# A change to a kernel

A Trainium2 kernel in Tile. Each change is traced through the code before it is run; then its result is given, and at the end why.

## The inputs

From the reference program:

~~~python
D_MODEL = 1024
BATCH = 1
SEQ = 256
DEPTH = 2
N_MIXERS = 2
N_CONV_LAYERS = (DEPTH + 1) // 2
N_MLA_LAYERS = DEPTH // 2
N_DENSE_LAYERS = (DEPTH + 1) // 2
N_MOE_LAYERS = DEPTH // 2
CONV_WIDTH = 3
N_HEADS = 8
QK_NOPE_DIM = 128
QK_ROPE_DIM = 64
QK_HEAD_DIM = QK_NOPE_DIM + QK_ROPE_DIM
V_HEAD_DIM = 128
Q_LORA_RANK = 384
KV_LORA_RANK = 256
ROPE_THETA = 10000.0
Q_BLOCK = 128
D_FF_DENSE = 2816
N_EXPERTS = 8
TOP_K = 2
D_FF_EXPERT = 2048
EPS = 1e-6
DEPTH_2 = 1
HEAD_DIM = 64
A_Q_HEADS = 8
A_KV_HEADS = 2
A_GROUP = A_Q_HEADS // A_KV_HEADS
B_HEADS = 4
B_V_DIM = 2 * HEAD_DIM
A_Q = A_Q_HEADS * HEAD_DIM
A_KV = A_KV_HEADS * HEAD_DIM
B_QK = B_HEADS * 2 * HEAD_DIM
B_V = B_HEADS * B_V_DIM
MIX_WIDTH = A_Q + B_V
IN_WIDTH = A_Q + 2 * A_KV + 2 * B_QK + B_V
D_FF = 4 * D_MODEL
GRID_W = 64
REL_BUCKETS = 32
REL_MAX_DIST = 128
_drawn_inputs = setup_inputs
def setup_inputs(seed=0):
    out = dict(first_inputs(seed))
    for name, value in second_inputs(seed + 1).items():
        if name != "x":
            out[name + "_2"] = value
    return out
def setup_inputs(seed=0):
    import zlib
    import numpy as np
    out = dict(_drawn_inputs(seed))
    spreads = {}
    factors = {'mla_q_a_norm': 8.0,
     'mla_kv_a_norm': 5.695,
     'mla_q_norm': 8.0,
     'mla_k_norm': 7.214,
     'a_q_norm_g_2': 8.0,
     'a_k_norm_g_2': 8.0,
     'b_k_norm_g_2': 10.461,
     'lambda_q1_2': 8.717,
     'lambda_k2_2': 24.414,
     'b_q_norm_g_2': 2.696,
     'b_subln_g_2': 5.709,
     'mlp_norm_g_2': 2.717}
    for name, (base, spread) in spreads.items():
        noise = np.random.default_rng([zlib.crc32(name.encode()), seed]).standard_normal(out[name].shape)
        drawn = base * np.exp(spread * noise) if base else spread * noise
        out[name] = __import__('jax').numpy.asarray(drawn.astype(out[name].dtype))
    for name, factor in factors.items():
        out[name] = (out[name] * factor).astype(out[name].dtype)
    return out
~~~

## The kernel

This version passes the check below. Parts that the changes do not touch are left out, as marked.

~~~python
import math
from contextlib import ExitStack
import numpy as np
import concourse.bass as bass
import concourse.tile as tile
from concourse import mybir
from concourse._compat import with_exitstack
F32 = mybir.dt.float32
F32R = mybir.dt.float32r
BF16 = mybir.dt.bfloat16
I32 = mybir.dt.int32
AF = mybir.ActivationFunctionType
OP = mybir.AluOpType
AX = mybir.AxisListType
P = 128
T = 256
D = 1024
KD = D // P
EPS = 1e-6
NEG = float(np.finfo(np.float32).min)
H, NOPE, ROPE, QK, DV = 8, 128, 64, 192, 128
QL, KL = 384, 256
FF = 2816
E, FE = 8, 2048
FF2 = 4096
LAMBDA_INIT = 0.8 - 0.6 * math.exp(-0.3 * 0)
RAW_BUFS = 8
UNIT_BUFS = 4
AHEAD = 2
IN_ORDER = (512, 0, 768, 1280, 256, 1024, 1536, 1792, 2048)
OUT_ORDER = (0, 512, 256, 768)
@with_exitstack
def block_kernel(ctx: ExitStack, tc: tile.TileContext, i, out):
    nc = tc.nc
    const = ctx.enter_context(tc.tile_pool(name="const", bufs=1))
    small = ctx.enter_context(tc.tile_pool(name="small", bufs=2))
    raws = ctx.enter_context(tc.tile_pool(name="raws", bufs=RAW_BUFS))
    units = ctx.enter_context(tc.tile_pool(name="units", bufs=UNIT_BUFS))
    acts = ctx.enter_context(tc.tile_pool(name="acts", bufs=2))
    hts = ctx.enter_context(tc.tile_pool(name="hts", bufs=2))
    psum = ctx.enter_context(tc.tile_pool(name="psum", bufs=8, space=bass.MemoryType.PSUM))
    dram = ctx.enter_context(tc.tile_pool(name="dram", bufs=1, space=bass.MemoryType.DRAM))
    def bank(name="bank"):
        return psum.tile([P, 512], F32, tag="b", name=name)
    def mm(o, lhsT, rhs, start, stop):
        nc.tensor.matmul(o, lhsT, rhs, start=start, stop=stop)
    def blocks(n, width=P):
        return [slice(k * width, (k + 1) * width) for k in range(n)]
    x = const.tile([P, 2, D], F32, name="x")
    for t in range(2):
        nc.sync.dma_start(x[:, t], i["x"][0, t * P : (t + 1) * P, :])
    def load(src, a, b):
        t = raws.tile([P, 2048], F32, tag="raw", name="raw")
        v = t[:, : a * b].rearrange("p (a b) -> p a b", a=a)
        nc.sync.dma_start(v, src.rearrange("(a p) b -> p a b", p=P))
        return v
    def split(v):
        a, b = v.shape[1], v.shape[2]
        hi = units.tile([P, 1024], F32R, tag="hi", name="w_hi")
        lo = units.tile([P, 1024], F32R, tag="lo", name="w_lo")
        hv = hi[:, : a * b].rearrange("p (a b) -> p a b", a=a)
        lv = lo[:, : a * b].rearrange("p (a b) -> p a b", a=a)
        nc.scalar.copy(hv, v)
        nc.vector.tensor_tensor(lv, v, hv.bitcast(F32), op=OP.subtract)
        return hv, lv
    def rows_of(w, order=None):
        for c in order or range(0, w.shape[0], 256):
            v = load(w[c : c + 256, :], 2, D)
            for k in range(2):
                yield split(v[:, k : k + 1])
    def columns_of(w):
        for c in range(0, w.shape[1], 256):
            v = load(w[:, c : c + 256], KD, 256)
            for fs in blocks(2):
                yield split(v[:, :, fs])
    def widths(n):
        return [min(512, n - c) // P for c in range(0, n, 512)]
# ... lines 78 to 90 left out
    def weight_parts():
        w = i["conv_w_in"][0]
        upper = [columns_of(w[:, g * D : (g + 1) * D]) for g in (1, 2, 0)]
        for _ in range(0, KD, 2):
# ... lines 95 to 104 left out
        for p, (qs, ks) in enumerate(zip(blocks(4, 384), blocks(4, 512))):
# ... lines 106 to 113 left out
        for e in range(E):
            for cs in blocks(FE // 512, 512):
# ... lines 116 to 120 left out
                if lower is not None:
                    for _ in range(4):
                        yield next(lower)
                if cs.start == 0:
                    lower = rows_of(i["moe_w_down"][0][e])
        yield from lower
# ... lines 127 to 134 left out
    ready = []
    def get():
        while len(ready) <= AHEAD:
            ready.append(next(stream, None))
        return ready.pop(0)
    def hilo(hi, lo, src, scale=None):
        if scale is None:
            nc.scalar.copy(hi, src)
            nc.vector.tensor_tensor(lo, src, hi.bitcast(F32), op=OP.subtract)
        else:
            nc.scalar.activation(hi, src, AF.Copy, scale=scale)
            nc.vector.scalar_tensor_tensor(lo, src, scale, hi.bitcast(F32), op0=OP.mult, op1=OP.subtract)
    def mm3(o, a_hi, a_lo, w_hi, w_lo, start, stop):
        mm(o, a_hi, w_hi, start, False)
        mm(o, a_lo, w_hi, False, False)
        mm(o, a_hi, w_lo, False, stop)
    def proj_T(h):
        o = bank().rearrange("p (f t) -> p f t", f=2)
        for f in range(2):
            hi, lo = get()
            for k in range(KD):
                mm(o[:, f], hi[:, k], h[0][:, k], k == 0, False)
                mm(o[:, f], hi[:, k], h[1][:, k], False, False)
            for k in range(KD):
                mm(o[:, f], lo[:, k], h[0][:, k], False, k == KD - 1)
        return o
    def new_acc():
        return [[bank("acc") for _ in range(2)] for _ in range(2)]
    def down(acc, parts, first=False, last=False):
        def one(t, n, a, k, w, start, stop):
            ts, ns = slice(t * P, (t + 1) * P), slice(n * 512, (n + 1) * 512)
            mm3(acc[t][n], a[0][:, k, ts], a[1][:, k, ts], w[0][:, 0, ns], w[1][:, 0, ns], start, stop)
        plain = parts[:-2] if last else parts
        for a, k in plain:
            w = get()
            for t in range(2):
                for n in range(2):
                    one(t, n, a, k, w, first, False)
            first = False
        if last:
            ws = [get() for _ in range(2)]
            for t in range(2):
                for n in range(2):
                    for (a, k), w in zip(parts[-2:], ws):
                        one(t, n, a, k, w, False, w is ws[1])
    ident = const.tile([P, P], F32, name="ident")
    nc.gpsimd.memset(ident, 1.0)
    nc.gpsimd.affine_select(ident, ident, pattern=[[-1, P]], base=0, channel_multiplier=1,
                            compare_op=OP.is_equal, fill=0.0)
    mhalf = const.tile([P, 32], F32, name="mhalf")
    nc.vector.memset(mhalf, -0.5)
    def row_bcast(pool, src, n, name, **kw):
        t = pool.tile([P, n], F32, name=name, **kw)
        nc.scalar.dma_start(t, bass.AP(tensor=src.tensor, offset=src.offset, ap=[[0, P], [1, n]]))
        return t
    gain_rows = iter([i["norm_mix"][0], i["norm_ffn"][0], i["norm_mix"][1], i["norm_ffn"][1],
                      i["attn_norm_g_2"][0], i["mlp_norm_g_2"][0]])
    def next_gain():
        src = next(gain_rows, None)
        return None if src is None else row_bcast(acts, src, D, "gain", bufs=1)
    gain = [next_gain()]
    cols = const.tile([P, 64], F32, name="cols")
    col_of = {}
    def columns(pool):
        rows = pool.tile([P, P], F32, name="rows")
        nc.vector.memset(rows, 0.0)
        r = 0
        for name, src, n in (
            ("cw0", i["conv_w"][0, 0], 8), ("cw1", i["conv_w"][0, 1], 8), ("cw2", i["conv_w"][0, 2], 8),
            ("qa", i["mla_q_a_norm"][0], 3), ("kva", i["mla_kv_a_norm"][0], 2),
            ("gq", i["mla_q_norm"][0][0:NOPE], 1), ("gk", i["mla_k_norm"][0][0:NOPE], 1),
            ("sub", i["b_subln_g_2"][0], 1), ("bq", i["b_q_norm_g_2"][0], 1), ("bk", i["b_k_norm_g_2"][0], 1),
        ):
            if name in ("bq", "bk"):
                for s in blocks(2, 64):
                    nc.scalar.dma_start(rows[r : r + 1, s], src.rearrange("(r p) -> r p", r=1))
            else:
                nc.scalar.dma_start(rows[r : r + n, :], src.rearrange("(r p) -> r p", p=P))
            col_of[name] = (r, n)
            r += n
        b = bank()
        nc.tensor.transpose(b[:, :P], rows, ident)
        nc.vector.tensor_copy(cols, b[:, :64])
        nc.vector.tensor_tensor(col("gk"), col("gk"), col("gq"), op=OP.mult)
        nc.vector.tensor_tensor(col("bk"), col("bk"), col("bq"), op=OP.mult)
        nc.vector.tensor_scalar(col("sub"), col("sub"), 1.0 - LAMBDA_INIT, None, op0=OP.mult)
    def col(name):
        r0, n = col_of[name]
        return cols[:, r0 : r0 + n]
    def power(ms, m):
        rs = small.tile([P, 32], F32, name="rs")
        nc.gpsimd.tensor_tensor(rs[:, :m], ms, mhalf[:, :m], op=OP.pow)
        return rs[:, :m]
    def norm(acc=None):
        hi = hts.tile([P, KD, T], F32R, tag="hT_hi", name="hT_hi")
        lo = hts.tile([P, KD, T], F32R, tag="hT_lo", name="hT_lo")
        xn = acts.tile([P, 2, D], F32, tag="xn", name="xn", bufs=1)
        g = gain[0]
        rs = []
        for t in range(2):
            ss = small.tile([P, 2], F32, name="ss")
            for n, ns in enumerate(blocks(2, 512)):
                if acc is not None:
                    nc.vector.tensor_tensor(x[:, t, ns], x[:, t, ns], acc[t][n], op=OP.add)
                nc.scalar.activation(xn[:, t, ns], x[:, t, ns], AF.Square, accum_out=ss[:, n : n + 1])
            ms = small.tile([P, 1], F32, name="ms")
            nc.vector.tensor_scalar(ms, ss[:, 0:1], ss[:, 1:2], 1.0 / D, op0=OP.add, op1=OP.mult)
            nc.vector.tensor_scalar(ms, ms, EPS, None, op0=OP.add)
            rs.append(power(ms, 1))
        for t, ts in enumerate(blocks(2)):
            for n, ns in enumerate(blocks(2, 512)):
                nc.vector.scalar_tensor_tensor(xn[:, t, ns], x[:, t, ns], rs[t], g[:, ns], op0=OP.mult, op1=OP.mult)
                b = bank()
                v = b.rearrange("p (k t) -> p k t", k=4)
                for k, ks in enumerate(blocks(8)[4 * n : 4 * n + 4]):
                    nc.tensor.transpose(v[:, k], xn[:, t, ks], ident)
                hilo(hi[:, 4 * n : 4 * n + 4, ts], lo[:, 4 * n : 4 * n + 4, ts], v)
        gain[0] = next_gain()
        return (hi, lo), xn
    def transposed(src, n, g):
        hi = hts.tile([P, n, T], F32R, tag="hT_hi", name="hT_hi")
        lo = hts.tile([P, n, T], F32R, tag="hT_lo", name="hT_lo")
        for k0 in range(0, n, 2):
            v = bank().rearrange("p (k t) -> p k t", k=2)
            m = min(2, n - k0)
            for k in range(k0, k0 + m):
                for t, ts in enumerate(blocks(2)):
                    nc.tensor.transpose(v[:, k - k0, ts], src[:, t, k * P : (k + 1) * P], ident)
            for k in range(k0, k0 + m):
                hilo(hi[:, k], lo[:, k], v[:, k - k0], g[:, k : k + 1])
        return hi, lo
    mla_tab = const.tile([P, 2, 4, 64], F32, name="mla_tab")
    axial_tab = const.tile([P, 2, 4, 64], F32, name="axial_tab")
    causal = const.tile([P, 384], F32, name="causal")
    lam = const.tile([P, 2], F32, name="lam")
    nlam = const.tile([P, 1], F32, name="nlam")
    wide_d = dram.tile([P, 4, 512], F32, name="wide_d")
    def mla_tables(pool):
        invf = row_bcast(pool, i["c_invf"], 32, "invf")
        posi = pool.tile([P, 2], I32, name="posi")
# ... lines 275 to 277 left out
        posf = pool.tile([P, 2], F32, name="posf")
        nc.vector.tensor_copy(posf, posi)
        angles = pool.tile([P, 2, 2, 32], F32, name="angles")
# ... lines 281 to 283 left out
        turns = pool.tile([P, 2, 32], F32, name="turns")
        whole = pool.tile([P, 2, 32], I32, name="whole")
# ... lines 286 to 293 left out
        over = pool.tile([P, 2, 32], F32, name="over")
# ... lines 295 to 303 left out
        sines = pool.tile([P, 2, 2, 32], F32, name="sines")
        nc.scalar.activation(sines, angles, AF.Sin)
        sin, cos = sines[:, 0], sines[:, 1]
        nsin = pool.tile([P, 2, 32], F32, name="nsin")
# ... lines 308 to 317 left out
    def axial_tables(pool):
        axc = pool.tile([P, 2, 64], F32, name="axc")
        axs = pool.tile([P, 2, 64], F32, name="axs")
# ... lines 321 to 331 left out
    def bias_rows(pool):
        rb = pool.tile([32, 4], F32, name="rb")
        nc.scalar.dma_start(rb, i["rel_bias_2"])
        onehot = pool.tile([32, 512], F32, name="onehot")
        nc.scalar.dma_start(onehot, i["c_bucket"])
        wide = pool.tile([4, 512], F32, name="wide")
        b = bank()
        mm(b[:4], rb, onehot, True, True)
        nc.vector.tensor_copy(wide, b[:4])
        nc.scalar.dma_start(wide_d.rearrange("p h c -> h p c"), wide[:, None, :].to_broadcast([4, P, 512]))
    def lambda_sums(pool):
        lams = [row_bcast(pool, i[f"lambda_{n}_2"][0], 64, f"lam_{n}") for n in ("q1", "k1", "q2", "k2")]
        lj = pool.tile([P, 64], F32, name="lj")
        for s in range(2):
            nc.vector.scalar_tensor_tensor(lj, lams[2 * s], 1.0, lams[2 * s + 1], op0=OP.mult, op1=OP.mult,
                                           accum_out=lam[:, s : s + 1])
    def negated_lambda():
        nc.scalar.activation(lam, lam, AF.Exp)
        nc.vector.tensor_tensor(nlam, lam[:, 1:2], lam[:, 0:1], op=OP.subtract)
        nc.vector.tensor_scalar(nlam, nlam, -LAMBDA_INIT, None, op0=OP.add)
    with tc.tile_pool(name="conv", bufs=2) as cp, tc.tile_pool(name="tables", bufs=1) as tp:
        h, _ = norm()
        y = [hts.tile([P, KD, T], F32R, tag=f"hT_{s}", name=f"y_{s}") for s in ("hi", "lo")]
        for f0 in range(0, KD, 2):
            pc = proj_T(h)
            c_sb = cp.tile([P, 2, T], F32, name="c_sb")
# ... lines 358 to 361 left out
            v = cp.tile([P, 2, T + 2], F32, name="v")
            nc.vector.memset(v[:, :, 0:2], 0.0)
            nc.vector.tensor_tensor(v[:, :, 2:], c_sb, pu, op=OP.mult)
            cv = cp.tile([P, 2, T], F32, name="cv")
            for f in range(2):
                cw = [col(f"cw{k}")[:, f0 + f : f0 + f + 1] for k in range(3)]
                nc.vector.tensor_scalar(cv[:, f], v[:, f, 0:T], cw[0], None, op0=OP.mult)
                for k in (1, 2):
                    nc.vector.scalar_tensor_tensor(cv[:, f], v[:, f, k : k + T], cw[k], cv[:, f],
                                                   op0=OP.mult, op1=OP.add)
            pb = proj_T(h)
            yv = cp.tile([P, 2, T], F32, name="yv")
# ... lines 374 to 376 left out
        acc = new_acc()
        down(acc, [(y, k) for k in range(KD)], True, True)
    def ffn(n_ff, make):
        acc, waiting = None, []
        sizes = widths(n_ff)
        for n, size in enumerate(sizes + [0]):
            made = [make() for _ in range(size // 2)]
            if n:
                acc = acc or new_acc()
                down(acc, waiting, n == 1, n == len(sizes))
            waiting = [(a, k) for a in made for k in range(2)]
        return acc
    def new_parts(pool, shape):
        return [pool.tile(shape, F32R, name=f"a_{s}") for s in ("hi", "lo")]
    h, _ = norm(acc)
    with tc.tile_pool(name="parts0", bufs=4) as parts:
        def gated():
            pg = proj_T(h)
            sg = acts.tile([P, 2, T], F32, tag="sg", name="sg")
            nc.scalar.activation(sg, pg, AF.Silu)
            pu = proj_T(h)
            nc.vector.tensor_tensor(sg, sg, pu, op=OP.mult)
            a = new_parts(parts, [P, 2, T])
            hilo(a[0], a[1], sg)
            return a
        acc = ffn(FF, gated)
    h, _ = norm(acc)
    with tc.tile_pool(name="mla", bufs=1) as mp, tc.tile_pool(name="heads", bufs=2) as hp:
        negated_lambda()
        acc = new_acc()
        cut = ((0, QL), (QL, KL + ROPE))
        for k in range(0, KD, 2):
            ws = [get(), get()]
            for t, ts in enumerate(blocks(2)):
                for n, (c, width) in enumerate(cut):
                    cs = slice(c, c + width)
                    for j, w in enumerate(ws):
                        mm3(acc[t][n][:, :width], h[0][:, k + j, ts], h[1][:, k + j, ts], w[0][:, 0, cs], w[1][:, 0, cs],
                            k + j == 0, k + j == KD - 1)
        room = acts.tile([P, 2, D], F32, tag="xn", name="room", bufs=1)
        cq, ckv, junk = room[:, :, :QL], room[:, :, QL : QL + KL], room[:, :, QL + KL :]
        ss = mp.tile([P, 4], F32, name="ss4")
        ms = mp.tile([P, 4], F32, name="ms4")
        kr = mp.tile([P, 2, ROPE], F32, name="kr")
        ssr = mp.tile([P, 2], F32, name="ssr")
        for t in range(2):
            nc.scalar.activation(cq[:, t], acc[t][0][:, :QL], AF.Square, accum_out=ss[:, 2 * t : 2 * t + 1])
            nc.scalar.activation(ckv[:, t], acc[t][1][:, :KL], AF.Square, accum_out=ss[:, 2 * t + 1 : 2 * t + 2])
            nc.vector.tensor_scalar(ms[:, 2 * t : 2 * t + 1], ss[:, 2 * t : 2 * t + 1], 1.0 / QL, EPS,
                                    op0=OP.mult, op1=OP.add)
            nc.vector.tensor_scalar(ms[:, 2 * t + 1 : 2 * t + 2], ss[:, 2 * t + 1 : 2 * t + 2], 1.0 / KL, EPS,
                                    op0=OP.mult, op1=OP.add)
            rs = power(ms[:, 2 * t : 2 * t + 2], 2)
            nc.vector.tensor_scalar(cq[:, t], acc[t][0][:, :QL], rs[:, 0:1], None, op0=OP.mult)
# ... lines 431 to 434 left out
        for t in range(2):
            nc.scalar.activation(junk[:, t, :ROPE], kr[:, t], AF.Square, accum_out=ssr[:, t : t + 1])
        nc.vector.tensor_scalar(ssr, ssr, 1.0 / QK, EPS, op0=OP.mult, op1=OP.add)
        def rotate(dst, src, tab, n, tmp):
            a, b = (v[:, None, :].to_broadcast([P, n, 64]) for v in tab)
            nc.vector.tensor_tensor(tmp, src, a, op=OP.mult)
            nc.vector.tensor_tensor(dst[:, :, 0:32], src[:, :, 32:64], b[:, :, 0:32], op=OP.mult)
            nc.vector.tensor_tensor(dst[:, :, 32:64], src[:, :, 0:32], b[:, :, 32:64], op=OP.mult)
            nc.gpsimd.tensor_tensor(dst, dst, tmp, op=OP.add)
        kr1 = mp.tile([P, 2, 1, ROPE], F32, name="kr1")
        krt = mp.tile([P, 1, ROPE], F32, name="krt")
        for t in range(2):
            rotate(kr1[:, t], kr[:, t, None, :], (mla_tab[:, t, 2], mla_tab[:, t, 3]), 1, krt)
        oT = [hts.tile([P, H, T], F32R, tag=f"hT_{s}", name=f"o_{s}") for s in ("hi", "lo")]
        def two_heads(p):
            wa, wb, wc = get(), get(), get()
            bq, bkv = [bank() for _ in range(2)], [bank() for _ in range(2)]
            for t, ts in enumerate(blocks(2)):
# ... lines 453 to 459 left out
            ss = hp.tile([P, 8], F32, name="ss8")
            junk = hp.tile([P, QK], F32, name="junk")
            for t in range(2):
                for hh in range(2):
                    c = 2 * t + hh
                    nc.scalar.activation(junk, qv[t][:, hh], AF.Square, accum_out=ss[:, c : c + 1])
                    nc.scalar.activation(junk[:, :NOPE], kv[t][:, hh, :NOPE], AF.Square, accum_out=ss[:, 4 + c : 5 + c])
            yield
            nc.vector.tensor_scalar(ss[:, 0:4], ss[:, 0:4], QK * EPS, None, op0=OP.add)
            for t in range(2):
                cs = slice(4 + 2 * t, 6 + 2 * t)
                nc.vector.tensor_scalar(ss[:, cs], ss[:, cs], 1.0 / QK, ssr[:, t : t + 1], op0=OP.mult, op1=OP.add)
            r = hp.tile([P, 8], F32, name="r8")
            nc.gpsimd.tensor_tensor(r, ss, mhalf[:, :8], op=OP.pow)
            q_sb = hp.tile([P, 2, 384], F32, name="q_sb")
            k_sb = hp.tile([P, 2, 384], F32, name="k_sb")
            v_sb = hp.tile([P, 2, 2, DV], F32, name="v_sb")
            tmp = hp.tile([P, 2, 2, ROPE], F32, name="tmp")
# ... lines 478 to 488 left out
            qT = hp.tile([P, 3, T], F32, name="qT")
            kT = hp.tile([P, 3, T], F32, name="kT")
# ... lines 491 to 503 left out
            for hh in range(2):
# ... lines 505 to 509 left out
                s = hp.tile([P, 384], F32, name="s", bufs=4)
                mx = hp.tile([P, 2], F32, name="mx", bufs=4)
                sm = hp.tile([P, 2], F32, name="sm", bufs=4)
# ... lines 513 to 527 left out
            for s, sm in probs:
# ... lines 529 to 531 left out
                pT = hp.tile([P, 384], F32, name="pT", bufs=4)
# ... lines 533 to 540 left out
        def advance(tasks):
            for task in list(tasks):
                if next(task, tasks) is tasks:
                    tasks.remove(task)
# ... lines 545 to 555 left out
        down(acc, [(oT, k) for k in range(4, 8)], False, True)
    with tc.tile_pool(name="moe", bufs=1) as ep, tc.tile_pool(name="parts1", bufs=3) as parts:
        slots = ep.tile([P, T], F32, name="slots")
        nc.gpsimd.iota(slots, pattern=[[1, T]], base=-4096, channel_multiplier=0, allow_small_or_imprecise_dtypes=True)
        pos = ep.tile([P, 2, E], F32, name="pos")
        gate = ep.tile([P, 2, E], F32, name="gate")
        most_i = ep.tile([P, 1], I32, name="most_i")
        h_hi = ep.tile([P, 2, D], F32R, name="h_hi")
        h_lo = ep.tile([P, 2, D], F32R, name="h_lo")
        with tc.tile_pool(name="route", bufs=1) as rp:
            wr = rp.tile([P, KD, E], F32, name="wr")
            nc.scalar.dma_start(wr, i["moe_router"][0].rearrange("(k p) e -> p k e", p=P))
            zero = rp.tile([P, 1, 1], F32, name="zero")
            nc.gpsimd.memset(zero, 0.0)
            wr_hi = rp.tile([P, KD, P], F32R, name="wr_hi")
            wr_lo = rp.tile([P, KD, P], F32R, name="wr_lo")
# ... lines 572 to 574 left out
            ones = rp.tile([P, P], BF16, name="ones")
            nc.gpsimd.memset(ones, 1.0)
            before = rp.tile([P, P], BF16, name="before")
            nc.gpsimd.affine_select(before, ones, pattern=[[1, P]], base=0, channel_multiplier=-1,
                                    compare_op=OP.is_gt, fill=0.0)
            lower = rp.tile([P, 2, E, E], F32, name="lower")
# ... lines 581 to 589 left out
            lT_sb = rp.tile([E, T], F32, name="lT_sb")
# ... lines 591 to 595 left out
            lg = rp.tile([P, 2, E], F32, name="lg")
            nc.vector.tensor_copy(lg, pl)
            gt = rp.tile([P, 2, E, E], F32, name="gt")
            eq = rp.tile([P, 2, E, E], F32, name="eq")
# ... lines 600 to 605 left out
            rank = rp.tile([P, 2, E], F32, name="rank")
            nc.vector.tensor_reduce(rank, gt, axis=AX.X, op=OP.add)
            sel = rp.tile([P, 2, E], F32, name="sel")
            nc.vector.tensor_scalar(sel, rank, 2.0, None, op0=OP.is_lt)
            selb = rp.tile([P, 2, E], BF16, name="selb")
# ... lines 611 to 618 left out
            most = rp.tile([P, 1], F32, name="most")
            nc.vector.tensor_reduce(most, pp[:, 2], axis=AX.X, op=OP.max)
            nc.vector.tensor_copy(most_i, most)
            def gates():
                mx = rp.tile([P, 2], F32, name="mxe")
                nc.vector.tensor_reduce(mx, lg, axis=AX.X, op=OP.max, negate=True)
                sm = rp.tile([P, 2, 2], F32, name="sme")
                for t in range(2):
                    nc.scalar.activation(gate[:, t], lg[:, t], AF.Exp, bias=mx[:, t : t + 1],
                                         accum_out=sm[:, 0, t : t + 1])
                nc.vector.reciprocal(sm[:, 0], sm[:, 0])
                for t in range(2):
                    nc.vector.scalar_tensor_tensor(gate[:, t], gate[:, t], sm[:, 0, t : t + 1], sel[:, t],
                                                   op0=OP.mult, op1=OP.mult)
                nc.vector.tensor_reduce(sm[:, 1], gate, axis=AX.X, op=OP.add)
                nc.vector.reciprocal(sm[:, 1], sm[:, 1])
                for t in range(2):
                    nc.vector.tensor_scalar(gate[:, t], gate[:, t], sm[:, 1, t : t + 1], None, op0=OP.mult)
            def choice(e0):
                pick = ep.tile([P, 2, 2, P], F32R, name="pick", bufs=2)
                for t in range(2):
                    nc.vector.tensor_tensor(pick[:, t], slots[:, None, :P].to_broadcast([P, 2, P]),
                                            pos[:, t, e0 : e0 + 2, None].to_broadcast([P, 2, P]), op=OP.is_equal)
                return pick
            pick = choice(0)
            nc.vector.tensor_tensor(h_lo, xn, h_hi.bitcast(F32), op=OP.subtract)
            gates()
        def gather(pick):
            hi = hts.tile([P, KD, T], F32R, tag="hT_hi", name="x_hi")
            lo = hts.tile([P, KD, T], F32R, tag="hT_lo", name="x_lo")
            for src, dst, copy in ((h_hi, hi, nc.scalar.copy), (h_lo, lo, nc.vector.tensor_copy)):
                for k0 in range(0, KD, 2):
                    v = bank().rearrange("p (k s) -> p k s", k=2)
                    for k in range(2):
                        ks = slice((k0 + k) * P, (k0 + k + 1) * P)
                        for t in range(2):
                            mm(v[:, k], src[:, t, ks], pick[:, t].rearrange("p e s -> p (e s)"), t == 0, t == 1)
                    copy(dst[:, k0 : k0 + 2], v)
            return hi, lo
        def placing(pick, e):
            put = ep.tile([P, T], F32R, name="put", bufs=2)
            gslot = ep.tile([P, 1], F32, name="gslot", bufs=2)
            b = bank()
            for t, ts in enumerate(blocks(2)):
                nc.tensor.transpose(b[:, ts], pick[:, t, e % 2].bitcast(F32), ident)
            for t in range(2):
                mm(b[:, T : T + 1], pick[:, t, e % 2].bitcast(F32), gate[:, t, e : e + 1], t == 0, t == 1)
            nc.scalar.copy(put, b[:, :T])
            nc.vector.tensor_copy(gslot, b[:, T : T + 1])
            return put, gslot
        def wide(xe):
            b = bank()
            for k0 in range(0, KD, 2):
                w = get()
                for k in range(2):
                    mm3(b, xe[0][:, k0 + k], xe[1][:, k0 + k], w[0][:, k], w[1][:, k], k0 + k == 0, k0 + k == KD - 1)
            return b
        def gated_y(place, yb):
            y = acts.tile([P, 2, D], F32R, tag="xn", name="y", bufs=1)
            for n, ns in enumerate(blocks(2, 512)):
                hilo(y[:, 0, ns], y[:, 1, ns], yb[n], place[1])
            return place[0], y
        def scatter(put, y):
            for n, ns in enumerate(blocks(2, 512)):
                for t, ts in enumerate(blocks(2)):
                    b = bank()
                    mm(b, put[:, ts], y[:, 0, ns], True, False)
                    mm(b, put[:, ts], y[:, 1, ns], False, True)
                    nc.vector.tensor_tensor(x[:, t, ns], x[:, t, ns], b, op=OP.add)
        NC = FE // 512
        pair = gather(pick)
        a = yb = place = done = None
        for g in range(E * NC + 1):
            e, c = divmod(g, NC)
            if g < E * NC:
                xe = [v[:, :, blocks(2)[e % 2]] for v in pair]
                if c == 0:
                    new_place = placing(pick, e)
                bg = wide(xe)
                sg = acts.tile([P, 512], F32, tag="sg", name="sg")
                nc.scalar.activation(sg, bg, AF.Silu)
                bu = wide(xe)
                nc.vector.tensor_tensor(sg, sg, bu, op=OP.mult)
            if done is not None:
                scatter(*done)
                done = None
            if g:
                c0 = (g - 1) % NC
                if c0 == 0:
                    yb = [bank("yb") for _ in range(2)]
                for k in range(4):
                    w = get()
                    for n, ns in enumerate(blocks(2, 512)):
                        mm3(yb[n], a[0][:, k], a[1][:, k], w[0][:, 0, ns], w[1][:, 0, ns],
                            c0 + k == 0, c0 == NC - 1 and k == 3)
                if c0 == NC - 1:
                    done = gated_y(place, yb)
            if g < E * NC:
                if c == 0:
                    place = new_place
                if c == NC - 1 and e % 2 == 1 and e + 1 < E:
                    pick = choice(e + 1)
                    pair = gather(pick)
                bt = bank()
                for fs in blocks(4):
                    nc.tensor.transpose(bt[:, fs], sg[:, fs], ident)
                a = new_parts(parts, [P, 4, P])
                hilo(a[0], a[1], bt.rearrange("p (f s) -> p f s", f=4))
        scatter(*done)
        wg_all, wu_all, wd_all = (i[f"moe_w_{n}"][0] for n in ("gate", "up", "down"))
        n_most = nc.values_load(most_i[0:1, 0:1], min_val=0, max_val=T)
        with tc.If(n_most > P), tc.tile_pool(name="rest", bufs=1) as rp:
            pick2 = rp.tile([P, 2, P], F32, name="pick2")
            put2 = rp.tile([P, T], F32, name="put2")
            g2 = rp.tile([P, 1], F32, name="g2")
            def streamed(src):
                w = rp.tile([P, 512], F32, name="w", bufs=2)
                nc.sync.dma_start(w, src)
                return w
            for e in range(E):
                for t in range(2):
                    nc.vector.tensor_tensor(pick2[:, t], slots[:, P:T], pos[:, t, e : e + 1].to_broadcast([P, P]),
                                            op=OP.is_equal)
                room = acts.tile([P, 2, D], F32, tag="xn", name="room", bufs=1)
                x2 = room[:, 0].rearrange("p (k s) -> p k s", k=KD)
                y2 = room[:, 1]
                b = bank()
                for t, ts in enumerate(blocks(2)):
                    nc.tensor.transpose(b[:, ts], pick2[:, t], ident)
                nc.vector.tensor_copy(put2, b[:, :T])
                b = bank()
                for t in range(2):
                    mm(b[:, 0:1], pick2[:, t], gate[:, t, e : e + 1], t == 0, t == 1)
                nc.vector.tensor_copy(g2, b[:, 0:1])
                for k0 in range(0, KD, 4):
                    v = bank().rearrange("p (k s) -> p k s", k=4)
                    for k in range(4):
                        ks = slice((k0 + k) * P, (k0 + k + 1) * P)
                        for t in range(2):
                            mm(v[:, k], h_hi[:, t, ks].bitcast(F32), pick2[:, t], t == 0, False)
                            mm(v[:, k], h_lo[:, t, ks].bitcast(F32), pick2[:, t], False, t == 1)
                    nc.vector.tensor_copy(x2[:, k0 : k0 + 4], v)
                yb = [bank("yb") for _ in range(2)]
                for c, cs in enumerate(blocks(NC, 512)):
                    both = []
                    for w_all in (wg_all, wu_all):
                        b = bank()
                        for k, ks in enumerate(blocks(KD)):
                            mm(b, x2[:, k], streamed(w_all[e][ks, cs]), k == 0, k == KD - 1)
                        both.append(b)
                    sg = acts.tile([P, 512], F32, tag="sg", name="sg")
                    nc.scalar.activation(sg, both[0], AF.Silu)
                    nc.vector.tensor_tensor(sg, sg, both[1], op=OP.mult)
                    bt = bank()
                    for fs in blocks(4):
                        nc.tensor.transpose(bt[:, fs], sg[:, fs], ident)
                    a2 = parts.tile([P, 4, P], F32, tag="a_hi", name="a2")
                    nc.vector.tensor_copy(a2, bt.rearrange("p (f s) -> p f s", f=4))
                    for f in range(4):
                        for n, ns in enumerate(blocks(2, 512)):
                            mm(yb[n], a2[:, f], streamed(wd_all[e][c * 512 + f * P : c * 512 + (f + 1) * P, ns]),
                               c + f == 0, c == NC - 1 and f == 3)
                for n, ns in enumerate(blocks(2, 512)):
                    nc.vector.tensor_scalar(y2[:, ns], yb[n], g2, None, op0=OP.mult)
                for t, ts in enumerate(blocks(2)):
                    for ns in blocks(2, 512):
                        b = bank()
                        mm(b, put2[:, ts], y2[:, ns], True, True)
                        nc.vector.tensor_tensor(x[:, t, ns], x[:, t, ns], b, op=OP.add)
    h, _ = norm()
    with tc.tile_pool(name="two", bufs=1) as bp, tc.tile_pool(name="heads2", bufs=2) as hp:
        bias = acts.tile([P, 2, 4, T], F32, tag="xn", name="bias", bufs=1)
        for t in range(2):
            nc.scalar.dma_start(
                bias[:, t],
                bass.AP(tensor=wide_d.tensor, offset=wide_d.offset + 255 - t * P, ap=[[2047, P], [512, 4], [1, T]]))
        aqT = bp.tile([P, 4, T], F32, name="aqT")
        akT = bp.tile([P, 2, T], F32, name="akT")
        bqT = bp.tile([P, 4, T], F32, name="bqT")
        bkT = bp.tile([P, 4, T], F32, name="bkT")
        va = bp.tile([P, 2, P], F32, name="va")
        vb = bp.tile([P, 2, 512], F32, name="vb")
        raq = bp.tile([P, 2, 2, 4], F32, name="raq")
        rbq = bp.tile([P, 2, 2, 4], F32, name="rbq")
        mT = [hts.tile([P, KD, T], F32R, tag=f"hT_{s}", name=f"m_{s}") for s in ("hi", "lo")]
        def columns_in():
            o = bank().rearrange("p (t c) -> p t c", t=2)
            ws = (get(), get())
            for t, ts in enumerate(blocks(2)):
                for k in range(KD):
                    w = ws[k // 4]
                    mm3(o[:, t], h[0][:, k, ts], h[1][:, k, ts], w[0][:, k % 4], w[1][:, k % 4], k == 0, k == KD - 1)
            return o
        def square_sums(v, n):
            sq = hp.tile([P, 2, n, 64], F32, name="sq", bufs=1)
            nc.scalar.activation(sq, v, AF.Square)
            ss = hp.tile([P, 2, n], F32, name="ss64")
            nc.vector.tensor_reduce(ss, sq, axis=AX.X, op=OP.add)
            return ss
        def power_of(dst, ss, a, b):
            nc.vector.tensor_scalar(ss, ss, a, b, op0=OP.mult, op1=OP.add)
            n = ss.shape[2]
            nc.gpsimd.tensor_tensor(dst, ss, mhalf[:, : 2 * n].rearrange("p (t h) -> p t h", t=2), op=OP.pow)
        def rotate2(dst, src, tab, n):
            tmp = hp.tile([P, 2, n, 64], F32, name="tmp2", bufs=1)
            for t in range(2):
                nc.vector.tensor_tensor(tmp[:, t], src[:, t], axial_tab[:, t, tab, None, :].to_broadcast([P, n, 64]),
                                        op=OP.mult)
                sv = axial_tab[:, t, tab + 1].rearrange("p (a s d) -> p a s d", a=2, s=2)
                dv, xv = (z[:, t].rearrange("p h (a s d) -> p h a s d", a=2, s=2) for z in (dst, src))
                for s in range(2):
                    nc.vector.tensor_tensor(dv[:, :, :, s], xv[:, :, :, 1 - s],
                                            sv[:, None, :, s].to_broadcast([P, n, 2, 16]), op=OP.mult)
            nc.gpsimd.tensor_tensor(dst, dst, tmp, op=OP.add)
        def turn(dst, y, copy):
            v = bank().rearrange("p (j t) -> p j t", j=2)
            for t, ts in enumerate(blocks(2)):
                for j in range(2):
                    nc.tensor.transpose(v[:, j, ts], y[:, t, j], ident)
            copy(dst, v)
        def keys_a():
# ... lines 840 to 844 left out
            rs = hp.tile([P, 2, 2], F32, name="rs2")
            power_of(rs, ss, 1.0 / 64, EPS)
            y = hp.tile([P, 2, 2, 64], F32, name="yk", bufs=1)
            rotate2(y, v, 2, 2)
            yd = hp.tile([P, 2, 2, 2, 64], F32, name="yd", bufs=1)
# ... lines 850 to 853 left out
        def queries_a(u):
            o = columns_in()
            v = o.rearrange("p t (h d) -> p t h d", h=4)
            ss = square_sums(v, 4)
            yield
            power_of(raq[:, u], ss, 1.0, 64 * EPS)
            y = hp.tile([P, 2, 4, 64], F32, name="yq")
            rotate2(y, v, 0, 4)
            yield
            turn(aqT[:, 2 * u : 2 * u + 2], y.rearrange("p t (j c) d -> p t j (c d)", j=2), nc.vector.tensor_copy)
        def queries_b(u):
            o = columns_in()
            v = o.rearrange("p t (h d) -> p t h d", h=4)
            ss = square_sums(v, 4)
            y = hp.tile([P, 2, 256], F32, name="yq")
            nc.scalar.copy(y, o)
            yield
            power_of(rbq[:, u], ss, 1.0, 64 * EPS)
            yield
            turn(bqT[:, 2 * u : 2 * u + 2], y.rearrange("p t (j c) -> p t j c", j=2), nc.vector.tensor_copy)
        def keys_b(u):
            o = columns_in()
            v = o.rearrange("p t (h d) -> p t h d", h=4)
            ss = square_sums(v, 4)
            yield
            rs = hp.tile([P, 2, 4], F32, name="rs4")
            power_of(rs, ss, 1.0 / 64, EPS)
            y = hp.tile([P, 2, 4, 64], F32, name="yq")
            nc.vector.tensor_tensor(y, v, rs[:, :, :, None].to_broadcast([P, 2, 4, 64]), op=OP.mult)
            yield
            turn(bkT[:, 2 * u : 2 * u + 2], y.rearrange("p t (j c) d -> p t j (c d)", j=2),
                 lambda d, s: nc.scalar.activation(d, s, AF.Copy, scale=col("bk")))
        def values_b(u):
            o = columns_in()
            nc.scalar.copy(vb[:, :, u * 256 : (u + 1) * 256], o)
            yield
        def scores(qT, kT, j, jk):
            res = [bank().rearrange("p (t k) -> p t k", t=2) for _ in range(2)]
            for t, ts in enumerate(blocks(2)):
                for c, rows in enumerate(blocks(2, 64)):
                    mm(res[c][:, t], qT[rows, j, ts], kT[rows, jk], True, True)
            return res
        def turned(s, copy):
            v = bank().rearrange("p (k q) -> p k q", k=2)
            for t, ts in enumerate(blocks(2)):
                for k, ks in enumerate(blocks(2)):
                    nc.tensor.transpose(v[:, k, ts], s[:, t, ks], ident)
            pT = hp.tile([P, 2, T], F32, name="pT", bufs=3)
            copy(pT, v)
            return pT
        def heads_a(j):
            probs = []
            for c, b in enumerate(scores(aqT, akT, j, j // 2)):
                s = hp.tile([P, 2, T], F32, name="s", bufs=5)
                rq = raq[:, j // 2, :, 2 * (j % 2) + c]
                mx = hp.tile([P, 2], F32, name="mx", bufs=4)
                nc.vector.tensor_reduce(mx, b, axis=AX.X, op=OP.max, negate=True)
                nc.vector.tensor_tensor(mx, mx, rq, op=OP.mult)
                sm = hp.tile([P, 2], F32, name="sm", bufs=4)
# ... lines 913 to 929 left out
        def heads_b(hh):
            probs = []
            for c, b in enumerate(scores(bqT, bkT, hh, hh)):
                s = hp.tile([P, 2, T], F32, name="s", bufs=5)
                rq = rbq[:, hh // 2, :, 2 * (hh % 2) + c]
                mx = hp.tile([P, 2], F32, name="mx", bufs=4)
                sm = hp.tile([P, 2], F32, name="sm", bufs=4)
# ... lines 937 to 959 left out
            ss = hp.tile([P, 2], F32, name="ssb")
            mb = hp.tile([P, 2, P], F32, name="mb")
# ... lines 962 to 964 left out
            rs = hp.tile([P, 2], F32, name="rsb")
# ... lines 966 to 972 left out
        at = {0: [keys_a()], 1: [queries_a(0)], 2: [queries_b(0)], 3: [keys_b(0), heads_a(0)],
              4: [queries_a(1), heads_a(1)], 5: [queries_b(1), heads_b(0)], 6: [keys_b(1), heads_b(1)],
              7: [values_b(0), heads_a(2)], 8: [values_b(1), heads_a(3), heads_b(2)], 9: [heads_b(3)]}
# ... lines 976 to 985 left out
        down(acc, [(mT, k) for k in (6, 7)], False, True)
    h, _ = norm(acc)
    with tc.tile_pool(name="parts2", bufs=4) as parts:
        def squared():
            pu = proj_T(h)
            r = acts.tile([P, 2, T], F32, tag="sg", name="sg")
            nc.scalar.activation(r, pu, AF.Relu)
            nc.vector.tensor_tensor(r, r, r, op=OP.mult)
            a = new_parts(parts, [P, 2, T])
            hilo(a[0], a[1], r)
            return a
        acc = ffn(FF2, squared)
    for t in range(2):
        for n, ns in enumerate(blocks(2, 512)):
# ... lines 1000 to 1019 left out
_INS = [
# ... lines 1021 to 1026 left out
def kernel(**inputs):
# ... lines 1028 to 1032 left out
    for name, a in given.items():
        arrays[f"in_{name}_dram"] = a
        aps[name] = nc.dram_tensor(f"in_{name}_dram", a.shape, mybir.dt.from_np(a.dtype), kind="ExternalInput").ap()
    out = nc.dram_tensor("out_0_dram", (1, T, D), F32, kind="ExternalOutput").ap()
# ... lines 1037 to 1041 left out
~~~

## The check

Each version is built for the chip and then run in the instruction-level simulator with its race detector on. The run must end, and the outputs must be finite and agree with the reference within bounds. A version can fail by a data race, a semaphore race, a deadlock, NaN or inf, wrong values, a read of memory that it has not written, or a refusal by the build. The simulator fills memory that was never written with NaN and refuses most reads of bytes that still belong to an earlier tile. Tile gives a tile its slot at its first write; tiles of one tag take their slots in the order in which the code first writes them, while other ready work may be reordered; a deadlock over slots is found when the kernel is built.

## Change 1, to the kernel above

~~~diff
--- before.py
+++ after.py
@@ -183,6 +183,8 @@
                             compare_op=OP.is_equal, fill=0.0)
     mhalf = const.tile([P, 32], F32, name="mhalf")
     nc.vector.memset(mhalf, -0.5)
+    warm = const.tile([P, 1], F32, name="warm")
+    nc.scalar.activation(warm, mhalf[:, 0:1], AF.Square)
     def row_bcast(pool, src, n, name, **kw):
         t = pool.tile([P, n], F32, name=name, **kw)
         nc.scalar.dma_start(t, bass.AP(tensor=src.tensor, offset=src.offset, ap=[[0, P], [1, n]]))
@@ -405,8 +407,8 @@
         negated_lambda()
         acc = new_acc()
         cut = ((0, QL), (QL, KL + ROPE))
-        for k in range(0, KD, 2):
-            ws = [get(), get()]
+        for k in range(0, KD, 4):
+            ws = [get() for _ in range(4)]
             for t, ts in enumerate(blocks(2)):
                 for n, (c, width) in enumerate(cut):
                     cs = slice(c, c + width)
@@ -686,10 +688,75 @@
                     mm(b, put[:, ts], y[:, 1, ns], False, True)
                     nc.vector.tensor_tensor(x[:, t, ns], x[:, t, ns], b, op=OP.add)
         NC = FE // 512
+        def the_rest():
+            wg_all, wu_all, wd_all = (i[f"moe_w_{n}"][0] for n in ("gate", "up", "down"))
+            n_most = nc.values_load(most_i[0:1, 0:1], min_val=0, max_val=T)
+            with tc.If(n_most > P), tc.tile_pool(name="rest", bufs=1) as rp:
+                pick2 = rp.tile([P, 2, P], F32, name="pick2")
+                put2 = rp.tile([P, T], F32, name="put2")
+                g2 = rp.tile([P, 1], F32, name="g2")
+                def streamed(src):
+                    w = rp.tile([P, 512], F32, name="w", bufs=2)
+                    nc.sync.dma_start(w, src)
+                    return w
+                for e in range(E):
+                    for t in range(2):
+                        nc.vector.tensor_tensor(pick2[:, t], slots[:, P:T], pos[:, t, e : e + 1].to_broadcast([P, P]),
+                                                op=OP.is_equal)
+                    room = acts.tile([P, 2, D], F32, tag="xn", name="room", bufs=1)
+                    x2 = room[:, 0].rearrange("p (k s) -> p k s", k=KD)
+                    y2 = room[:, 1]
+                    b = bank()
+                    for t, ts in enumerate(blocks(2)):
+                        nc.tensor.transpose(b[:, ts], pick2[:, t], ident)
+                    nc.vector.tensor_copy(put2, b[:, :T])
+                    b = bank()
+                    for t in range(2):
+                        mm(b[:, 0:1], pick2[:, t], gate[:, t, e : e + 1], t == 0, t == 1)
+                    nc.vector.tensor_copy(g2, b[:, 0:1])
+                    for k0 in range(0, KD, 4):
+                        v = bank().rearrange("p (k s) -> p k s", k=4)
+                        for k in range(4):
+                            ks = slice((k0 + k) * P, (k0 + k + 1) * P)
+                            for t in range(2):
+                                mm(v[:, k], h_hi[:, t, ks].bitcast(F32), pick2[:, t], t == 0, False)
+                                mm(v[:, k], h_lo[:, t, ks].bitcast(F32), pick2[:, t], False, t == 1)
+                        nc.vector.tensor_copy(x2[:, k0 : k0 + 4], v)
+                    yb = [bank("yb") for _ in range(2)]
+                    for c, cs in enumerate(blocks(NC, 512)):
+                        both = []
+                        for w_all in (wg_all, wu_all):
+                            b = bank()
+                            for k, ks in enumerate(blocks(KD)):
+                                mm(b, x2[:, k], streamed(w_all[e][ks, cs]), k == 0, k == KD - 1)
+                            both.append(b)
+                        sg = acts.tile([P, 512], F32, tag="sg", name="sg")
+                        nc.scalar.activation(sg, both[0], AF.Silu)
+                        nc.vector.tensor_tensor(sg, sg, both[1], op=OP.mult)
+                        bt = bank()
+                        for fs in blocks(4):
+                            nc.tensor.transpose(bt[:, fs], sg[:, fs], ident)
+                        a2 = parts.tile([P, 4, P], F32, tag="a_hi", name="a2")
+                        nc.vector.tensor_copy(a2, bt.rearrange("p (f s) -> p f s", f=4))
+                        for f in range(4):
+                            for n, ns in enumerate(blocks(2, 512)):
+                                mm(yb[n], a2[:, f], streamed(wd_all[e][c * 512 + f * P : c * 512 + (f + 1) * P, ns]),
+                                   c + f == 0, c == NC - 1 and f == 3)
+                    for n, ns in enumerate(blocks(2, 512)):
+                        nc.vector.tensor_scalar(y2[:, ns], yb[n], g2, None, op0=OP.mult)
+                    for t, ts in enumerate(blocks(2)):
+                        for ns in blocks(2, 512):
+                            b = bank()
+                            mm(b, put2[:, ts], y2[:, ns], True, True)
+                            nc.vector.tensor_tensor(x[:, t, ns], x[:, t, ns], b, op=OP.add)
         pair = gather(pick)
         a = yb = place = done = None
         for g in range(E * NC + 1):
             e, c = divmod(g, NC)
+            if (e, c) == (2, 1):
+                scatter(*done)
+                done = None
+                the_rest()
             if g < E * NC:
                 xe = [v[:, :, blocks(2)[e % 2]] for v in pair]
                 if c == 0:
@@ -725,66 +792,6 @@
                 a = new_parts(parts, [P, 4, P])
                 hilo(a[0], a[1], bt.rearrange("p (f s) -> p f s", f=4))
         scatter(*done)
-        wg_all, wu_all, wd_all = (i[f"moe_w_{n}"][0] for n in ("gate", "up", "down"))
-        n_most = nc.values_load(most_i[0:1, 0:1], min_val=0, max_val=T)
-        with tc.If(n_most > P), tc.tile_pool(name="rest", bufs=1) as rp:
-            pick2 = rp.tile([P, 2, P], F32, name="pick2")
-            put2 = rp.tile([P, T], F32, name="put2")
-            g2 = rp.tile([P, 1], F32, name="g2")
-            def streamed(src):
-                w = rp.tile([P, 512], F32, name="w", bufs=2)
-                nc.sync.dma_start(w, src)
-                return w
-            for e in range(E):
-                for t in range(2):
-                    nc.vector.tensor_tensor(pick2[:, t], slots[:, P:T], pos[:, t, e : e + 1].to_broadcast([P, P]),
-                                            op=OP.is_equal)
-                room = acts.tile([P, 2, D], F32, tag="xn", name="room", bufs=1)
-                x2 = room[:, 0].rearrange("p (k s) -> p k s", k=KD)
-                y2 = room[:, 1]
-                b = bank()
-                for t, ts in enumerate(blocks(2)):
-                    nc.tensor.transpose(b[:, ts], pick2[:, t], ident)
-                nc.vector.tensor_copy(put2, b[:, :T])
-                b = bank()
-                for t in range(2):
-                    mm(b[:, 0:1], pick2[:, t], gate[:, t, e : e + 1], t == 0, t == 1)
-                nc.vector.tensor_copy(g2, b[:, 0:1])
-                for k0 in range(0, KD, 4):
-                    v = bank().rearrange("p (k s) -> p k s", k=4)
-                    for k in range(4):
-                        ks = slice((k0 + k) * P, (k0 + k + 1) * P)
-                        for t in range(2):
-                            mm(v[:, k], h_hi[:, t, ks].bitcast(F32), pick2[:, t], t == 0, False)
-                            mm(v[:, k], h_lo[:, t, ks].bitcast(F32), pick2[:, t], False, t == 1)
-                    nc.vector.tensor_copy(x2[:, k0 : k0 + 4], v)
-                yb = [bank("yb") for _ in range(2)]
-                for c, cs in enumerate(blocks(NC, 512)):
-                    both = []
-                    for w_all in (wg_all, wu_all):
-                        b = bank()
-                        for k, ks in enumerate(blocks(KD)):
-                            mm(b, x2[:, k], streamed(w_all[e][ks, cs]), k == 0, k == KD - 1)
-                        both.append(b)
-                    sg = acts.tile([P, 512], F32, tag="sg", name="sg")
-                    nc.scalar.activation(sg, both[0], AF.Silu)
-                    nc.vector.tensor_tensor(sg, sg, both[1], op=OP.mult)
-                    bt = bank()
-                    for fs in blocks(4):
-                        nc.tensor.transpose(bt[:, fs], sg[:, fs], ident)
-                    a2 = parts.tile([P, 4, P], F32, tag="a_hi", name="a2")
-                    nc.vector.tensor_copy(a2, bt.rearrange("p (f s) -> p f s", f=4))
-                    for f in range(4):
-                        for n, ns in enumerate(blocks(2, 512)):
-                            mm(yb[n], a2[:, f], streamed(wd_all[e][c * 512 + f * P : c * 512 + (f + 1) * P, ns]),
-                               c + f == 0, c == NC - 1 and f == 3)
-                for n, ns in enumerate(blocks(2, 512)):
-                    nc.vector.tensor_scalar(y2[:, ns], yb[n], g2, None, op0=OP.mult)
-                for t, ts in enumerate(blocks(2)):
-                    for ns in blocks(2, 512):
-                        b = bank()
-                        mm(b, put2[:, ts], y2[:, ns], True, True)
-                        nc.vector.tensor_tensor(x[:, t, ns], x[:, t, ns], b, op=OP.add)
     h, _ = norm()
     with tc.tile_pool(name="two", bufs=1) as bp, tc.tile_pool(name="heads2", bufs=2) as hp:
         bias = acts.tile([P, 2, 4, T], F32, tag="xn", name="bias", bufs=1)
~~~

### Trace

1. The diff, hunk by hunk.
 - Hunk 1: adds a `const` tile `warm` [P,1] F32 and a ScalarE Square reading `mhalf[:, 0:1]`.
 - Hunk 2: the MLA down loop steps by 4 and takes four `get()` results per trip. Touches unit tags `hi` and `lo` (4 slots each) and the four `acc` banks.
 - Hunk 3: wraps the overflow block as `the_rest()` and calls it at `(e, c) == (2, 1)`, after an early `scatter(*done)`. Touches PSUM tag `b`, `acts` tags `xn` and `sg`, `parts` tag `a_hi`, pool `rest`, tile `x`, and the value loaded from `most_i`.
 - Hunk 4: removes the same block after the final `scatter(*done)`.

2. `nc.scalar.activation(warm, mhalf[:, 0:1], AF.Square)`. The operands are SBUF F32 [128,1], legal for ScalarE. The bytes of `mhalf` come from `nc.vector.memset(mhalf, -0.5)` two lines above, so Tile gives the read a wait on VectorE. Nothing reads `warm`, and the only other writers of `mhalf` would be later ones; none is printed. The next ScalarE work is the DMA issue in `row_bcast`, which shares no bytes with it. Growth is one padded column.

3. Hunk 2, indices. `KD` is 8, so k takes 0 and 4, and `enumerate(ws)` gives j = 0..3. `k + j` runs 0..3 and then 4..7. `start` is true only at 0, on the first matmul of each of `acc[0][0]`, `acc[0][1]`, `acc[1][0]`, `acc[1][1]`; `stop` only at 7. Each group has its own bank, so no `first_mm` clears another group's bits, the hazard that the Trainium skill's PSUM page describes. Units consumed: 2 × 4 = 8, as 4 × 2 before, so the stream stays aligned with later `get()` calls. The stream's MLA lines (`weight_parts`) are partly left out, but the count taken does not move.

4. Hunk 2, slots. Can holding four units with `AHEAD = 2` deadlock over `UNIT_BUFS = 4`? `get()` fills `ready` to three and pops one, so two units are already made on entry: call them u0 and u1.
 - Trip k=0: the four calls make u2, u3, u4, u5 and return u0..u3. The code writes u4 and u5 before it writes the matmuls that read u0..u3.
 - u0..u3 take the four slots. u4 must have a slot released by u0, whose last readers are the trip's matmuls.
 - Those matmuls need u0..u3, `h` and `acc`, and nothing of u4 or u5. First writes within the tag keep their order, but the matmuls are other ready work and may pass the blocked split. u4 and u5 then follow.
 - Trip k=4: it returns u4..u7 and makes u6..u9. u6 and u7 take the slots of u2 and u3 after trip 0's matmuls; u8 and u9 wait for u4 and u5. The trip needs only u4..u7, exactly four.
 There is no cycle.

5. Hunk 2, raws. A blocked split holds its raw tile, and later loads queue behind eight raw slots. No matmul of the trip needs a load later than u7's, and u7's raw tile is requested at most a few tiles after u4's. This does not close a cycle.

6. Hunk 3, is `done` set at g=9? `NC` is 4, so g=9 gives e=2, c=1.
 - g=8: e=2, c=0; `done` is None at its scatter test (expert 0's was scattered at g=5). Then c0 = 7 % 4 = 3, the last down chunk of expert 1, and `done = gated_y(place, yb)` runs with `place` still expert 1's, because `place = new_place` comes later in the body.
 - g=9: `scatter(*done)` has a tuple, and `done = None` keeps the later test from adding it twice.
 - g=32: e=8, c=0; expert 7's `done` is set and the scatter after the loop still takes it. Every expert is scattered once.

7. Names inside `the_rest`. `i`, `nc`, `slots`, `pos`, `gate`, `most_i`, `h_hi`, `h_lo`, `parts`, `acts`, `x`, `ident`, `NC` are bound before the call. `b`, `sg`, `yb`, `bt`, `e`, `c`, `rp` are local, so the outer `yb`, `e` and `c` are not overwritten. `gates()` writes `gate` and `most_i` is written before the route pool closes. `pos` has a left-out writer, but `choice(0)` already read it ahead of the loop.

8. What is live across the If at g=9? Instructions inside it cannot mix with those outside, so here any slot it needs must be freed by earlier code.
 - PSUM: the yb banks of expert 1 were read by `gated_y` at g=8; `bt` was read by `hilo`; the scatter's banks are read by its adds. None stays live. The If's own peak is two `yb`, two `both` and `bt`: five of eight.
 - `xn`, one slot: expert 1's `y` is last read by the scatter just before the call. The eight `room` tiles follow in turn, and the next `y` is written at g=12. Without the early scatter this would have been a cycle; `scatter(*done)` closes it.
 - `sg`: g=8's tile was read by the transposes.

9. `a_hi`, three slots: here a tile does stay live. At the end of g=8, `a = new_parts(parts, [P, 4, P])` is written, and its readers are the `mm3(yb[n], a[0]...` lines of g=9, after the If. Inside, `a2` is first written 8 × 4 = 32 times under this tag. g=7's tile was read at g=8, so two slots are free. The first `a2` takes one, the second the other, and the third takes the first's after that chunk's matmuls have read it. Slots come from a free pool, so a2 never needs the slot of `a`. A fixed rotation would have wanted it at the third write, but slot allocation is not by rotation.

10. Other tiles across the If: `pair` (tag `hT_hi`/`hT_lo`), `put`, `gslot` and `pick` keep their slots, since the block allocates none of those tags. The two ready units are already requested, and `streamed` has its own `w` tag with two buffers. Pool `rest` opens above the same pools as before, with all tags of `ep`, `parts` and `acts` already in use, so its space does not grow.

11. Values. The block adds into `x`, as every scatter does, and reads `h_hi`, `h_lo`, not `x`. Moving it earlier changes only the order of float additions. Adds to `x` are all VectorE and tracked by Tile. The waits of the removed block leave with it; `norm()` now follows the last scatter, which writes the final `x`.

12. Weighing. No fault was found that holds on any printed path. The riskiest new access is `a2 = parts.tile([P, 4, P], F32, tag="a_hi", name="a2")` while g=8's `a` waits for readers beyond the If; `parts1` with `bufs=3` leaves two free slots, which closes it. The next risk is four held units against four slots, closed by matmuls that need only those four. A deadlock would be the likeliest failure if the builder were stricter. The forecast is a pass.

Verdict before the run: it passes the check (chance of passing: 86 in 100).

### Result

The version deadlocked.

~~~text
DeadlockException: Deadlock detected!
Tile gain_12621 (needed by I-12622, InstDMACopy from kernel.py::190) is waiting for a slot of tag 'gain' (without tag= or offset=, a tile's tag is its name) of pool 'acts' (bufs=1); all of that tag's slots are held by gain_4143.
Tile pick_11209 (needed by I-11210, InstTensorTensor from kernel.py::642) is waiting for a slot of tag 'pick' (without tag= or offset=, a tile's tag is its name) of pool 'moe' (bufs=2); all of that tag's slots are held by pick_5425, pick_9924.
Tile w_hi_8902 (needed by I-8904, InstTensorCopy from kernel.py::63) is waiting for a slot of tag 'hi' of pool 'units' (bufs=4); all of that tag's slots are held by w_hi_5613, w_hi_5623, w_hi_8880, w_hi_8890.
Tile a2_5791 (needed by I-5677, BassTileConditionalBlock from kernel.py::694) is waiting for a slot of tag 'a_hi' of pool 'parts1' (bufs=3); only 1 of that tag's slots is held (by a_hi_5643), but this control-flow block can't start until as many are free as its body uses.
Tile raw_9095 (needed by I-9096, InstDMACopy from kernel.py::55) is waiting for a slot of tag 'raw' (without tag= or offset=, a tile's tag is its name) of pool 'raws' (bufs=8); all of that tag's slots are held by raw_8900, raw_8925, raw_8947, raw_8972, raw_8994, raw_9026, raw_9048, raw_9073.
If the tiles on a line above must be live at the same time, raise bufs= for their tag or give some of them another tag.
  line 1044, in kernel: with tile.TileContext(nc) as tc:
~~~

## Trying a fix

The line for `a2_5791` names the `BassTileConditionalBlock`: `a_hi` of `parts1` has 3 slots, one held by `a_hi_5643`, and the block starts only when as many are free as its body uses, so two are too few. The body writes `a2` 32 times under that tag. Change 1's `the_rest()` call at `(2, 1)` comes after g=8 writes `a`, whose `mm3(yb[n], a[0]...)` readers follow at g=9. They wait for the block and it waits for their slot. Step 9 counted two free slots as enough. The other lines (`gain`, `pick`, `hi`, `raw`) are likely work queued behind. A repair can keep `a2` out of a tag live across the If. A tag in `rest` does so at any `bufs`; raising `parts1`'s count could raise the body's use too.

~~~diff
--- before.py
+++ after.py
@@ -737,5 +737,5 @@
                         for fs in blocks(4):
                             nc.tensor.transpose(bt[:, fs], sg[:, fs], ident)
-                        a2 = parts.tile([P, 4, P], F32, tag="a_hi", name="a2")
+                        a2 = rp.tile([P, 4, P], F32, name="a2")
                         nc.vector.tensor_copy(a2, bt.rearrange("p (f s) -> p f s", f=4))
                         for f in range(4):
~~~

The block now asks nothing of `a_hi`, so g=8's `a` may stay live across it. Its remaining shared tags, `b`, `xn` and `sg`, have all earlier tiles read before the call. One `a2` slot serves the 32 tiles in turn, since each chunk's matmuls need no later tile. Pool `rest` grows by 2 KiB to about 8 KiB per partition, below the closed `route` pool's printed tiles. The remaining risk is a second slot conflict that the first message hid. Chance of passing: 88 in 100.

The patched version passed the check.

The run confirms that `a2` under `a_hi` closed the cycle and that no second slot conflict was hidden (the patched version was not run on a chip). The patch cures the fault and keeps the early block. It gives up slack inside the block: with one slot, each chunk's copy into `a2` waits for the previous chunk's matmuls. A separate tag for `a2` in `parts` with `bufs=1` would be another place. Hunks 1 and 2 were not tested alone.

## Why change 1 failed

A conditional block starts only when each tag that its body uses has as many free slots as the body needs. The rule comes from the message, which does not print the body's count; since two free slots did not suffice, it is evidently all three. In the passing kernel the block followed the last `scatter(*done)`, when every `a` had been read, so no `a_hi` tile was live across it.

On a chip. The build stops while the instructions are being ordered, so no program exists and nothing reaches a chip.

The trace in hindsight. Step 9 went wrong. It found the live `a` and the 32 writes of `a2`, then closed with "so a2 never needs the slot of `a`", counting slots tile by tile as if the body were straight-line code. What a conditional block must have free before it starts was assumed, not checked. Step 8 had already said that "any slot it needs must be freed by earlier code"; with more requests for `a_hi` than slots, a tile held across the block was the thing to fear. `bufs=3`, the 32 requests and the readers after `the_rest()` were all printed.

Step 8's PSUM argument, "five of eight", used the same peak count. Its conclusion stands because every bank had been read by then. Step 12 repeated step 9's closing and left the deadlock to a builder that might be "stricter". Its second risk, the four held units of step 4, is also in the patched version, which passed.

To carry over. When a Tile conditional block is moved into a loop, list each tag its body allocates and check that the tiles of that tag that are live across the block and that the body does not use leave as many slots free as the body uses.
